# A change to a kernel

A Trainium2 kernel in raw Bass. Each change is traced through the code before it is run; then its result is given, and at the end why.

## The inputs

From the reference program:

~~~python
D_MODEL = 1024
BATCH = 1
SEQ = 512
DEPTH = 2
D_MIX = D_MODEL
DN_HEADS = 4
DN_DK = 128
DN_DV = 128
DN_CONV = 4
DN_CHUNK = 64
DN_WIDTH = DN_HEADS * DN_DV
DN_KEY_WIDTH = DN_HEADS * DN_DK
GLA_HEADS = 4
GLA_DK = 64
GLA_DV = 128
GLA_GATE_RANK = 16
GLA_TAU = 16.0
GLA_CHUNK = 16
GLA_WIDTH = GLA_HEADS * GLA_DV
GLA_KEY_WIDTH = GLA_HEADS * GLA_DK
IN_SIZES = (DN_KEY_WIDTH, DN_KEY_WIDTH, DN_WIDTH,
            DN_WIDTH,
            DN_HEADS, DN_HEADS,
            GLA_KEY_WIDTH, GLA_KEY_WIDTH, GLA_WIDTH,
            GLA_WIDTH,
            GLA_GATE_RANK)
D_IN_PROJ = 3 * 512 + 512 + 4 + 4 + 256 + 256 + 512 + 512 + 16
DEEPNORM_ALPHA = (2.0 * DEPTH) ** 0.25
DEEPNORM_BETA = (8.0 * DEPTH) ** -0.25
NORM_EPS = 1e-6
N_MIXERS = 3
BLOCK = 128
EPS = 1e-6
NEG = -1e30
SB_HEADS = 16
SB_HEAD_DIM = 64
DIL_GROUPS = ((128, 1), (512, 4), (2048, 16))
DIL_HEADS = 8
DIL_HEAD_DIM = 64
N_BUCKETS = 32
BUCKET_MAX_DIST = 2048
MLA_HEADS = 16
MLA_Q_RANK = 384
def setup_inputs(seed=0):
    out = dict(first_inputs(seed))
    for name, value in second_inputs(seed + 1).items():
        if name != "x":
            out[name + "_2"] = value
    return out
def setup_inputs(seed=0):
    import zlib
    import numpy as np
    out = dict(_drawn_inputs(seed))
    spreads = {}
    factors = {'gla_gate_b': 3.691, 'dn_norm_g': 7.785, 'gla_norm_g': 8.0}
    for name, (base, spread) in spreads.items():
        noise = np.random.default_rng([zlib.crc32(name.encode()), seed]).standard_normal(out[name].shape)
        drawn = base * np.exp(spread * noise) if base else spread * noise
        out[name] = __import__('jax').numpy.asarray(drawn.astype(out[name].dtype))
    for name, factor in factors.items():
        out[name] = (out[name] * factor).astype(out[name].dtype)
    return out
~~~

## The kernel

This version passes the check below. Parts that the changes do not touch are left out, as marked.

~~~python
import math
from collections import Counter, namedtuple
from contextlib import ExitStack, contextmanager
import numpy as np
import concourse.bass as bass
from concourse import mybir
F32 = mybir.dt.float32
F32R = mybir.dt.float32r
I32 = mybir.dt.int32
ALU = mybir.AluOpType
ACT = mybir.ActivationFunctionType
AX_X = mybir.AxisListType.X
P = 128
T = 512
D = 1024
KD = D // P
TT = T // P
LAYERS = 2
CHUNK = 2048
# ... lines 20 to 26 left out
OUT_CHUNKS = 4
HYBRID_CHUNKS = PROJ_CHUNKS + OUT_CHUNKS
SB_HEADS = 16
SB_CHUNKS = 12
DIL_HEADS = 8
# ... lines 32 to 54 left out
ROW_TILE = 32
ROW_TILES = P // ROW_TILE
# ... lines 57 to 64 left out
K_IDENT, K_ONES, K_NEGTRI, K_NEGONES, K_SPREAD = [P * n for n in range(5)]
# ... lines 66 to 107 left out
def sbuf(nc, name, shape, dtype):
    NAMES[name] += 1
    return nc.sbuf_tensor(f"{name}_{NAMES[name]}", shape, dtype)
@contextmanager
def phase(nc, *names, landed=()):
    stack = ExitStack()
    NAMES["phase"] += 1
    sems = {n: stack.enter_context(nc.semaphore(f"{n}_{NAMES['phase']}")) for n in names}
    for s in USED:
        nc.sync.sem_clear(s)
    for held in HELD:
        held.close()
    yield named(**sems)
    HELD[:] = [stack]
    USED[:] = [*sems.values(), *landed]
# ... lines 123 to 132 left out
def groups(eng, first, end, total, body):
    if first == 0:
        body(0)
        first = 1
# ... lines 137 to 147 left out
class Stream:
    def __init__(self, k, weights, base, chunks, cols, pieces, inputs, source, ahead, ready=0):
        self.ahead, self.next_landed = ahead, k.next_landed
        self.ready = ready
        self.raw, self.whi, self.wlo = k.raw, k.whi, k.wlo
        self.landed = k.landed
        self.weights, self.base, self.chunks, self.cols = weights, base, chunks, cols
# ... lines 155 to 158 left out
    def load(self, sp, s, between=None):
# ... lines 160 to 175 left out
        if self.ahead is not None:
            weights, index, cols = self.ahead
# ... lines 178 to 180 left out
    def input_high(self, act, s, first=0, end=None):
# ... lines 182 to 188 left out
    def input_low(self, dve, s, first=0, end=None):
# ... lines 190 to 193 left out
    def low(self, dve, s, c, u):
        dve.wait_ge(s.high, c + 1 - self.ready)
        dve.tensor_tensor(self.wlo[:, u, 0:self.cols], self.raw[:, u, 0:self.cols],
                          self.whi[:, u, 0:self.cols].bitcast(F32), ALU.subtract).then_inc(s.split, 1)
# ... lines 198 to 224 left out
    def feature_tile(self, pe, out, u, block0, blocks, k0, start, stop, split=None):
# ... lines 226 to 252 left out
    def products(self, pe, s, i, ps, freed=None, per_tile=1):
# ... lines 254 to 262 left out
    def token_products(self, pe, s, i, ps, tokens=None):
# ... lines 264 to 279 left out
def hybrid_projections(nc, k, layer, h, gla):
    ps, par, con, x = k.ps, h.par, k.con, k.x
# ... lines 282 to 287 left out
    with operands(nc, k, KD), ExitStack() as stack, phase(
# ... lines 289 to 320 left out
        with nc.Block() as block:
# ... lines 322 to 335 left out
            def _(pe):
                def pair(j):
# ... lines 338 to 348 left out
                    for hd in range(HEADS):
                        rows = slice(64 * (hd % 2), 64 * (hd % 2) + 64)
# ... lines 351 to 389 left out
                def small_rows(tiles):
                    for j in tiles:
                        if layer == 0 and j % (KD // 2) == 0:
                            pe.wait_ge(k.x_landed[j // (KD // 2)], 16)
                        part = slice(ROW_TILE * (j % ROW_TILES), ROW_TILE * (j % ROW_TILES + 1))
# ... lines 395 to 760 left out
def delta_gates(nc, k, h, a):
    ps, par, con = k.ps, h.par, k.con
    ident, incl = con[:, K_IDENT:K_IDENT + P], k.hcon[:, H_INCL:H_INCL + P]
    q, kk, v = h.qkv[:, 0:4], h.qkv[:, 4:8], h.qkv[:, 8:12]
    with ExitStack() as stack, phase(
# ... lines 766 to 774 left out
        with nc.Block() as block:
# ... lines 776 to 821 left out
            def _(pool):
                for n in range(HEADS):
                    pool.wait_ge(s.decay, n + 1)
                    pool.affine_select(out=decay[:, :, n], in_=decay[:, :, n], compare_op=ALU.is_ge, fill=0.0, base=0,
                                       pattern=[[0, TT], [1, P]], channel_multiplier=-1).then_inc(s.masked, 1)
# ... lines 827 to 878 left out
def solve(nc, k, layer, h, a):
    ps, con = k.ps, k.con
# ... lines 881 to 886 left out
    with ExitStack() as stack, phase(
# ... lines 888 to 904 left out
        with nc.Block() as block:
# ... lines 906 to 983 left out
            def _(dve):
                def first(t):
# ... lines 986 to 989 left out
                def update(n, t):
                    dve.wait_ge(s.both, 4 * (n - 1) + t + 1)
                    if n == last:
                        xu, new = xt[0:half, t, :, half:], both_bank(t, 1)[0:half, :, half:]
                    elif n == mid:
                        lo, hi = halves(0)
                        xl = x[hi, t, :, lo]
                        dve.tensor_tensor(xl, xl, both_bank(t, 0)[hi, :, lo], ALU.subtract).then_inc(s.inv, 1)
# ... lines 998 to 1000 left out
                        xu, new = xt[lo, t, :, hi], both_bank(t, 1)[lo, :, hi]
                    else:
                        xl = lower(x[:, t], n)
                        dve.tensor_tensor(xl, xl, lower(both_bank(t, 0), n), ALU.subtract).then_inc(s.inv, 1)
                        xu, new = upper(xt[:, t], n), upper(both_bank(t, 1), n)
                    dve.tensor_tensor(xu, xu, new, ALU.subtract).then_inc(s.inv_t, 1)
# ... lines 1007 to 1020 left out
def scans(nc, k, h, a, gla, squares):
    ps = k.ps
    with ExitStack() as stack, phase(nc, "zero", "carried", "rest", "solved", "values", "out", "out_copy", "added", "state",
# ... lines 1024 to 1026 left out
        end = TT - 1
        def bank(n):
            return ps[:, n].rearrange("p (h i) -> p h i", h=HEADS)
        with nc.Block() as block:
            @block.tensor
            def _(pe):
# ... lines 1033 to 1047 left out
                for t in range(TT):
# ... lines 1049 to 1074 left out
                    if t >= 1:
                        pe.wait_ge(s.out_copy, t)
# ... lines 1077 to 1083 left out
            def _(dve):
                dve.memset(gst[:], 0.0).then_inc(s.zero, 1)
                for t in range(TT):
                    if t:
                        dve.wait_ge(s.carried, t)
                        dve.tensor_tensor(z[:], a.vb[:, t], bank(0), ALU.subtract).then_inc(s.rest, 1)
                    if t == end:
                        break
                    old, new = states[t % 2], states[(t + 1) % 2]
                    dve.wait_ge(s.added, t + 1)
                    if t == 0:
                        dve.tensor_copy(new[:], bank(2)).then_inc(s.state, 1)
                    else:
                        dve.wait_ge(s.out, t)
                        for hd in range(HEADS):
                            dve.scalar_tensor_tensor(new[:, hd], old[:, hd], a.elast[:, hd, t:t + 1], bank(2)[:, hd],
                                                     ALU.mult, ALU.add).then_inc(s.state, 1)
                    dve.wait_ge(s.gla_added, t + 1)
                    if t == 0:
                        dve.wait_ge(s.zero, 1)
                        for y in range(2):
                            rows = slice(64 * y, 64 * y + 64)
                            dve.tensor_copy(gst.rearrange("p (f y) i -> p y f i", y=2)[rows, y],
                                            bank(4).rearrange("p (f y) i -> p y f i", y=2)[rows, y]).then_inc(s.gla_state, 1)
                        continue
                    dve.wait_ge(s.gla_out, t + 1)
                    for hd in range(HEADS):
                        rows = slice(64 * (hd % 2), 64 * (hd % 2) + 64)
# ... lines 1112 to 1115 left out
            def _(act):
                for t in range(TT):
# ... lines 1118 to 1122 left out
                    act.copy(h.qkv[:, 0:HEADS, t * P:(t + 1) * P], bank(3)).then_inc(s.out_copy, 1)
# ... lines 1124 to 1134 left out
def norms_and_output(nc, k, layer, h, squares):
    ps, con, par, x = k.ps, k.con, h.par, k.x
# ... lines 1137 to 1139 left out
    with operands(nc, k, KD), ExitStack() as stack, phase(
# ... lines 1141 to 1143 left out
        before = stack.enter_context(sbuf(nc, "residual_back", [P, KD, T], F32))
# ... lines 1145 to 1149 left out
        with nc.Block() as block:
# ... lines 1151 to 1188 left out
            def _(act):
                def inverse(j):
# ... lines 1191 to 1195 left out
                    act.activation(inv[:, j % 4], inv[:, j % 4], ACT.Exp, scale=-0.5).then_inc(s.inv_norm, 1)
# ... lines 1197 to 1220 left out
                act.activation(k.norm[:, 1], rest, ACT.Exp, scale=-0.5).then_inc(s.deviation, 1)
            @block.gpsimd
            def _(pool):
# ... lines 1224 to 1227 left out
                pool.tensor_tensor(some, x[:, 0], x[:, 1], ALU.add).then_inc(s.first_sum, 1)
# ... lines 1229 to 1241 left out
            def _(dve):
# ... lines 1243 to 1256 left out
                for tile in range(early):
                    dve.wait_ge(s.made, tile + 1)
                    dve.scalar_tensor_tensor(x[:, tile], before[:, tile], ALPHA, ps[:, tile],
                                             ALU.mult, ALU.add).then_inc(s.freed, 1)
# ... lines 1261 to 1264 left out
                def centred(tile):
                    if tile < early:
                        dve.tensor_tensor(x[:, tile], x[:, tile], middle, ALU.subtract).then_inc(s.centred, 1)
# ... lines 1268 to 1270 left out
                    dve.tensor_tensor(x[:, tile], before[:, tile], ps[:, tile], ALU.add).then_inc(s.centred, 1)
                def left_over(tile):
                    dve.tensor_tensor(x[:, tile], x[:, tile], k.norm[:, 0], ALU.subtract).then_inc(s.left_over, 1)
# ... lines 1274 to 1291 left out
                dve.scalar_tensor_tensor(rest, ps[:, 2], 1.0 / D, some, ALU.mult, ALU.subtract).then_inc(s.variance, 1)
# ... lines 1293 to 1299 left out
def add_squares(eng, s, sq, total, tiles=KD):
    for tile in range(1, tiles):
# ... lines 1302 to 1304 left out
        eng.tensor_tensor(total[:], total[:] if tile > 1 else sq[:, 0], sq[:, tile % 3], ALU.add).then_inc(s.added, 1)
def total_of_squares(pe, k, s, ready):
    ones = k.con[:, K_ONES:K_ONES + P]
# ... lines 1308 to 1311 left out
def inverse_root(act, k, ready, log_done, done, out=None):
    act.wait_ge(ready, 1)
    act.activation(k.norm[:, 0], k.ps[:, 7], ACT.Ln, bias=k.con[:, K_EPS:K_EPS + 1], scale=1.0 / D).then_inc(log_done, 1)
    act.wait_ge(log_done, 1)
    act.activation(k.norm[:, 0] if out is None else out, k.norm[:, 0], ACT.Exp, scale=-0.5).then_inc(done, 1)
def output_product(nc, k, weights, base, source, out, ahead):
    ps = k.ps
    chunks, per, banks = OUT_CHUNKS, 2, 4
    with operands(nc, k, KD), ExitStack() as stack, phase(
            nc, *GEMM, "square", "added", "out_sum", "inv_ln", "inv_out", "next_high", "next_low", landed=k.landed) as s:
        sq = stack.enter_context(sbuf(nc, "squares", [P, 3, T], F32))
        st = Stream(k, weights, base, chunks, CHUNK, per, KD, source, ahead)
        with nc.Block() as block:
# ... lines 1325 to 1328 left out
            def _(act):
                st.high(act, s, 0, 0)
                st.input_high(act, s)
                for c in range(1, chunks + 2):
                    if c < chunks:
                        st.high(act, s, c, c % 2)
                    elif c == chunks:
                        st.next_high(act, s)
                    if c >= 2:
                        for tile in range(per * (c - 2), per * (c - 1)):
# ... lines 1339 to 1348 left out
            def _(dve):
                st.low(dve, s, 0, 0)
                st.input_low(dve, s)
                for c in range(chunks):
# ... lines 1353 to 1356 left out
                    for n in range(per):
                        tile = per * c + n
# ... lines 1359 to 1364 left out
            def _(pe):
                st.wake(pe)
                for c in range(chunks):
                    pe.wait_ge(s.split, c + 1)
                    for n in range(per):
                        tile = per * c + n
# ... lines 1371 to 1375 left out
def hybrid_layer(nc, k, layer):
    with ExitStack() as stack:
        def sb(name, shape):
            return stack.enter_context(sbuf(nc, name, shape, F32))
# ... lines 1380 to 1384 left out
        with ExitStack() as inner:
            def sb2(name, shape):
                return inner.enter_context(sbuf(nc, name, shape, F32))
# ... lines 1388 to 1400 left out
def t5_buckets(dist):
    exact = N_BUCKETS // 2
    d = np.maximum(dist, 1).astype(np.float32)
    large = exact + (np.log(d / np.float32(exact)) / np.float32(math.log(BUCKET_MAX_DIST / exact))
                     * np.float32(N_BUCKETS - exact)).astype(np.int32)
    return np.where(dist < exact, dist, np.minimum(large, N_BUCKETS - 1))
def bucket_onehots():
    out = np.zeros((N_BUCKETS + 1, DIL_GROUPS, 384), np.float32)
    for g, rate in enumerate(DIL_RATES):
# ... lines 1410 to 1416 left out
def rms_norm(nc, k, m, gain, store):
    ps, x = k.ps, k.x
    ident = k.con[:, K_IDENT:K_IDENT + P]
    by_pool, by_tensor, by_vector = (0, 2, 4, 5), (1, 3, 6), (7,)
    with phase(nc, "scaled", "scaled_in_bank", "summed", "done", "done_act", "done_pool", "stored") as s:
        with nc.Block() as block:
            @block.sync
            def _(sp):
                for tiles, done in ((by_pool, s.done_pool), (by_vector, s.done)):
                    for n, j in enumerate(tiles):
# ... lines 1427 to 1430 left out
            def _(pe):
                for n, j in enumerate(by_tensor):
                    pe.matmul(ps[:, n], ident, x[:, j], start=True, stop=False)
                for n, j in enumerate(by_tensor):
# ... lines 1435 to 1437 left out
            def _(act):
                for n, j in enumerate(by_tensor):
# ... lines 1440 to 1444 left out
            def _(dve):
                for j in range(KD):
                    g = k.second[:, C_GAIN + gain * KD + j:C_GAIN + gain * KD + j + 1]
                    if j in by_vector:
# ... lines 1449 to 1451 left out
                        dve.tensor_tensor(x[:, j], x[:, j], ps[:, 4], ALU.add).then_inc(s.done, 1)
# ... lines 1453 to 1455 left out
            def _(pool):
                for j in by_pool:
                    pool.wait_ge(s.scaled, j + 1)
                    pool.tensor_tensor(x[:, j], x[:, j], m[:, j], ALU.add).then_inc(s.done_pool, 1)
def stick_projections(nc, k, squares, qk, v):
    ps, con, x = k.ps, k.con, k.x
    ones, eps, ident = con[:, K_ONES:K_ONES + P], con[:, K_EPS:K_EPS + 1], con[:, K_IDENT:K_IDENT + P]
# ... lines 1463 to 1467 left out
    with operands(nc, k, KD), ExitStack() as stack, phase(
            nc, *GEMM, "v_freed", "left_over", "scaled_x", "new_x", "square", "added", "x_sum", "inv_ln", "inv_norm", "turned", "column", landed=k.landed) as s:
        inv = stack.enter_context(sbuf(nc, "inverse_rms", [P, T], F32))
        col = stack.enter_context(sbuf(nc, "inverse_columns", [P, TT], F32))
# ... lines 1472 to 1474 left out
        with nc.Block() as block:
# ... lines 1476 to 1479 left out
            def _(pe):
                def freed(tile):
# ... lines 1482 to 1484 left out
                    elif last >= 0:
# ... lines 1486 to 1522 left out
            def _(act):
# ... lines 1524 to 1537 left out
                act.activation(inv[:], inv[:], ACT.Exp, scale=-0.5).then_inc(s.inv_norm, 1)
# ... lines 1539 to 1551 left out
            def _(dve):
                def evacuate(tile):
                    dve.wait_ge(s.made, tile + 1)
                    if tile < KD:
                        dve.scalar_tensor_tensor(qk[:, tile], bank(tile), 64 ** -0.5, inv[:], ALU.mult, ALU.mult) \
                            .then_inc(s.freed, 1)
                    else:
                        dve.tensor_tensor(qk[:, tile], bank(tile), inv[:], ALU.mult).then_inc(s.freed, 1)
                def in_low(j):
                    dve.wait_ge(s.new_x, j + 1)
                    dve.wait_ge(s.in_hi, j + 1)
                    dve.scalar_tensor_tensor(k.alo[:, j], x[:, j], gain(j), k.ahi[:, j].bitcast(F32), ALU.mult,
                                             ALU.subtract).then_inc(s.in_lo, 1)
                for j in range(KD):
                    if j >= 3:
                        dve.wait_ge(s.left_over, j - 2)
                    dve.tensor_tensor(x[:, j], x[:, j], k.norm[:, 1], ALU.mult).then_inc(s.scaled_x, 1)
                    if j + 3 < KD:
                        dve.tensor_tensor(x[:, j + 3], x[:, j + 3], k.norm[:, 0], ALU.subtract).then_inc(s.left_over, 1)
                    if j >= 1:
                        in_low(j - 1)
                    if j == 2:
                        st.low(dve, s, 1, 1)
                in_low(KD - 1)
                st.low(dve, s, 2, 0)
                dve.wait_ge(s.inv_norm, 1)
                for c in range(first_v):
                    if c >= 2:
                        st.low(dve, s, c + 1, (c + 1) % 2)
                    evacuate(2 * c)
                    evacuate(2 * c + 1)
                    if c == 4:
                        dve.wait_ge(s.turned, 1)
                        dve.tensor_copy(col[:], ps[:, 6].rearrange("p (t i) -> p t i", t=TT)[:, :, 0]).then_inc(s.column, 1)
                for c in range(first_v + 1, SB_CHUNKS):
                    st.low(dve, s, c, c % 2)
            @block.gpsimd
            def _(pool):
                for j in range(1, KD):
                    pool.wait_ge(s.square, j + 1)
                    if j > 1:
                        pool.wait_ge(s.added, j - 1)
                    pool.tensor_tensor(k.total[:], k.total[:] if j > 1 else squares[:, 0], squares[:, j], ALU.add) \
# ... lines 1595 to 1614 stand in the diff
                for g, w in enumerate(BIAS_WIDTH):
                    rows = bass.AP(k.bias_rows.tensor, g * DIL_HEADS * 384, [[384, DIL_HEADS], [0, P], [1, w]])
                    sp.dma_start(k.bias_by_row[g], rows).then_inc(s.bias_repeated, 16)
                sp.wait_ge(s.bias_repeated, 16 * DIL_GROUPS)
# ... lines 1619 to 1658 stand in the diff
                    if u >= 1:
                        values(u - 1)
                    if u + 3 < n_units:
                        scores(u + 3)
# ... lines 1663 to 1710 stand in the diff
                    if u >= 1:
# ... lines 1712 to 1738 stand in the diff
def feed_forward(nc, k, layer, m, ahead):
    ps, con, x = k.ps, k.con, k.x
    ones, eps = con[:, K_ONES:K_ONES + P], con[:, K_EPS:K_EPS + 1]
    taps = k.second[:, C_FTAP:C_FTAP + 2 * 3 * 2 * KF].rearrange("p (l w y c) -> p l w y c", l=2, w=3, y=2)
    bias = k.second[:, C_FBIAS:C_FBIAS + 2 * 2 * KF].rearrange("p (l y c) -> p l y c", l=2, y=2)
    half_chunks = DOWN_BLOCKS + KD
    chunks = 2 * half_chunks
    down_cols = DOWN_BLOCKS * P
    banks = 6
    catch_up = 5
    def is_up(c):
        return c % half_chunks < DOWN_BLOCKS
    def tiles_before(c):
        return sum(2 if is_up(m) else 1 for m in range(c))
    def gain(which, j):
        at = C_GAIN + (4 * layer + which) * KD + j
        return k.second[:, at:at + 1]
    with operands(nc, k, KD), ExitStack() as stack, phase(
            nc, "split", "high", "made", "freed", "in_hi", "in_lo", "x_sum", "x_ln", "inv_x", "scaled",
            "new_x", "x_square", "x_added", "first_half", "tap", "conv", "silu", "product", "h_hi", "h_lo", "square", "added",
            "out_sum", "inv_ln", "inv_out", "next_high", "next_low",
            landed=k.landed) as s:
        def sb(name, shape, dtype=F32):
            return stack.enter_context(sbuf(nc, name, shape, dtype))
        ahi, alo, raw, whi, wlo = k.ahi, k.alo, k.raw, k.whi, k.wlo
        hhi, hlo = sb("hidden_high", [P, DOWN_BLOCKS, T], F32R), sb("hidden_low", [P, DOWN_BLOCKS, T], F32R)
        up = sb("up_scaled", [P, 2, 2, T])
        y = sb("conv", [P, 2, 2, T])
        sq = up.rearrange("p a y t -> p (a y) t")
        inv_x = sb("inverse_rms", [P, T])
        def x_square(j):
            return (up if j < 4 else y)[:, j // 2 % 2, j % 2]
        def load(sp, c):
            if c > 2:
                sp.wait_ge(s.split, c - 2)
            if c >= chunks:
                weights, index, cols = ahead
                sp.dma_start(raw[:, c % 2, 0:cols], weights[index + c - chunks]).then_inc(k.next_landed[c % 2], 16)
            elif is_up(c):
# ... lines 1778 to 1782 left out
        def high(act, c):
            if c >= chunks:
                return
            if c == 1:
                act.wait_ge(k.landed[1], 16)
                act.copy(whi[:, 1, HALF:], raw[:, 1, HALF:]).then_inc(s.high, 1)
# ... lines 1789 to 1793 left out
            act.copy(whi[:, c % 2, 0:cols], raw[:, c % 2, 0:cols]).then_inc(s.high, 1)
        def low(dve, c):
            if c >= chunks:
                return
            if c == 1:
                dve.wait_ge(s.high, 1)
                dve.tensor_tensor(wlo[:, 1, HALF:], raw[:, 1, HALF:], whi[:, 1, HALF:].bitcast(F32),
                                  ALU.subtract).then_inc(s.split, 1)
                return
            cols = CHUNK if is_up(c) else down_cols
            dve.wait_ge(s.high, c)
            dve.tensor_tensor(wlo[:, c % 2, 0:cols], raw[:, c % 2, 0:cols], whi[:, c % 2, 0:cols].bitcast(F32),
                              ALU.subtract).then_inc(s.split, 1)
        def products(pe, q, c, block, hi, lo, start, stop):
            u = c % 2
            out = ps[:, q % banks]
            wh, wl = whi[:, u, block * P:(block + 1) * P], wlo[:, u, block * P:(block + 1) * P]
# ... lines 1811 to 1813 left out
        with nc.Block() as block:
# ... lines 1815 to 1819 left out
            def _(pe):
# ... lines 1821 to 1824 left out
                def down_block(c, b):
# ... lines 1826 to 1828 left out
                    elif c == chunks - 1 and b == KD - 1:
                        mm.then_inc(s.first_half, 1)
                for _ in range(WAKE):
                    pe.matmul(ps[:, 6], ones, con[:, 0:T], start=True, stop=True)
# ... lines 1833 to 1839 left out
                for c in range(2, chunks):
# ... lines 1841 to 1852 left out
                    elif at >= DOWN_BLOCKS + 2:
# ... lines 1854 to 1856 left out
                    elif at == DOWN_BLOCKS:
# ... lines 1858 to 1871 left out
            def _(act):
# ... lines 1873 to 1883 left out
                act.activation(inv_x[:], inv_x[:], ACT.Exp, scale=-0.5).then_inc(s.inv_x, 1)
# ... lines 1885 to 1890 left out
                for c in range(chunks):
                    half, at = c // half_chunks, c % half_chunks
                    q = tiles_before(c)
                    if is_up(c):
# ... lines 1895 to 1906 left out
                        elif c >= 5:
# ... lines 1908 to 1910 left out
                    else:
                        j = at - DOWN_BLOCKS
                        high(act, c + 2)
                        if c == chunks - 1 and ahead is not None:
                            act.wait_ge(k.next_landed[0], 16)
                            act.wait_ge(s.made, tiles_before(c))
                            act.copy(whi[:, 0], raw[:, 0]).then_inc(s.next_high, 1)
                            act.wait_ge(k.next_landed[1], 16)
                            act.wait_ge(s.first_half, 1)
                            act.copy(whi[:, 1, 0:HALF], raw[:, 1, 0:HALF]).then_inc(s.next_high, 1)
                        elif c == chunks - 1:
# ... lines 1922 to 1932 left out
            def _(pool):
                pool.wait_ge(s.split, 1)
                for j in range(1, KD):
# ... lines 1936 to 1938 left out
                    pool.tensor_tensor(k.total[:], k.total[:] if j > 1 else x_square(0), x_square(j), ALU.add) \
# ... lines 1940 to 1943 left out
            def _(dve):
                def in_low(j):
                    dve.wait_ge(s.in_hi, j + 1)
                    dve.scalar_tensor_tensor(alo[:, j], x[:, j], gain(2, j), ahi[:, j].bitcast(F32), ALU.mult,
                                             ALU.subtract).then_inc(s.in_lo, 1)
                for j in range(KD):
# ... lines 1950 to 1954 left out
                    dve.tensor_tensor(x[:, j], x[:, j], m[:, j], ALU.add).then_inc(s.new_x, 1)
# ... lines 1956 to 1965 left out
                def conv(n, yy):
                    dve.wait_ge(s.tap, 2 * n + yy + 1)
                    for back in (1, 2):
                        if back == 2:
                            dve.wait_ge(s.conv, 4 * n + 2 * yy + 1)
                        dve.scalar_tensor_tensor(y[:, n % 2, yy, back:], up[:, n % 2, yy, 0:T - back],
                                                 taps[:, layer, 2 - back, yy, n:n + 1], y[:, n % 2, yy, back:],
                                                 ALU.mult, ALU.add).then_inc(s.conv, 1)
                def h_low(n):
                    dve.wait_ge(s.h_hi, n + 1)
                    dve.tensor_tensor(hlo[:, n % DOWN_BLOCKS], y[:, n % 2, 0], hhi[:, n % DOWN_BLOCKS].bitcast(F32),
                                      ALU.subtract).then_inc(s.h_lo, 1)
                for c in range(chunks):
                    half, at = c // half_chunks, c % half_chunks
                    q = tiles_before(c)
                    if is_up(c):
# ... lines 1982 to 1989 left out
                        elif c >= 6:
# ... lines 1991 to 2004 left out
                    else:
                        j = at - DOWN_BLOCKS
                        low(dve, c + 1)
                        if c == chunks - 1 and ahead is not None:
                            dve.wait_ge(s.next_high, 1)
                            dve.tensor_tensor(wlo[:, 0], raw[:, 0], whi[:, 0].bitcast(F32), ALU.subtract) \
# ... lines 2011 to 2014 left out
                        else:
                            dve.tensor_tensor(m[:, j], m[:, j], ps[:, q % banks], ALU.add).then_inc(s.freed, 1)
                if ahead is not None:
                    dve.wait_ge(s.next_high, 2)
                    dve.tensor_tensor(wlo[:, 1, 0:HALF], raw[:, 1, 0:HALF], whi[:, 1, 0:HALF].bitcast(F32), ALU.subtract) \
# ... lines 2020 to 2022 left out
EARLY_UNITS = 2
# ... lines 2024 to 2026 left out
def unit_scores(pe, out, q, kk, unit):
    g, t, h0, heads, keys = unit
    for hd in range(h0, h0 + heads):
        rows = slice(64 * (hd % 2), 64 * (hd % 2) + 64)
        at = (hd - h0) // 2 * keys * P
        f = 4 * g + hd // 2
        mm = pe.matmul(out[:, hd % 2, at:at + keys * P], q[rows, f, t * P:(t + 1) * P],
                       kk[rows, f, (t + 1 - keys) * P:(t + 1) * P], start=True, stop=True)
# ... lines 2035 to 2046 left out
    return act.activation(x, x, ACT.Exp, bias=top[:, TT * g + t, hd:hd + 1], accum_out=total[:, TT * g + t, hd:hd + 1])
def dilated_projections(nc, k, m, inv, squares, q, kk, v, tables, sc, top, total):
    ps, con, x = k.ps, k.con, k.x
# ... lines 2050 to 2060 left out
    with operands(nc, k, KD), ExitStack() as stack, phase(
            nc, *GEMM, "v_freed", "x_sum", "inv_ln", "inv_x", "scaled", "new_x", "square", "added",
            "turned", "column", "table", "scores", "half", "biased", "exp", landed=k.landed) as s:
        units = dilated_units()[:EARLY_UNITS]
# ... lines 2065 to 2068 left out
        with nc.Block() as block:
            @block.sync
            def _(sp):
                for c in range(2, DIL_CHUNKS + 2):
# ... lines 2073 to 2079 left out
                    if c == 6:
                        sp.wait_ge(s.new_x, KD)
                        for g, w in enumerate(BIAS_WIDTH):
                            width = 2 * P if g == 0 else P
# ... lines 2084 to 2087 left out
            def _(pe):
# ... lines 2089 to 2118 left out
                for g in range(DIL_GROUPS):
                    for u in range(2):
                        st.split(pe, s, first_v + 2 * g + u)
                        if g == DIL_GROUPS - 1:
# ... lines 2123 to 2126 left out
                            unit_scores(pe, ps[:, 6:8], q, kk, units[u]).then_inc(s.scores, 1)
# ... lines 2128 to 2135 left out
            def _(act):
# ... lines 2137 to 2147 left out
                act.activation(inv, inv, ACT.Exp, scale=-0.5).then_inc(s.inv_x, 1)
# ... lines 2149 to 2151 left out
                for g in range(DIL_GROUPS):
                    st.high(act, s, first_v + 2 * g + 1, 1)
                    if g == DIL_GROUPS - 1:
                        for n, unit in enumerate(units):
                            act.wait_ge(s.biased, n + 1)
                            for hd in range(unit[2], unit[2] + unit[3]):
                                unit_exp(act, sc[:, n], top, total, unit, hd).then_inc(s.exp, 1)
# ... lines 2159 to 2166 left out
            def _(dve):
                def in_low(j):
                    dve.wait_ge(s.in_hi, j + 1)
                    dve.scalar_tensor_tensor(k.alo[:, j], x[:, j], gain(4, j), k.ahi[:, j].bitcast(F32), ALU.mult,
                                             ALU.subtract).then_inc(s.in_lo, 1)
# ... lines 2172 to 2181 left out
                for j in range(KD):
# ... lines 2183 to 2187 left out
                    dve.tensor_tensor(x[:, j], x[:, j], m[:, j], ALU.add).then_inc(s.new_x, 1)
# ... lines 2189 to 2206 left out
                for n, unit in enumerate(units):
# ... lines 2208 to 2210 left out
                    for y in range(2):
                        dve.tensor_tensor(dst[:, y], ps[:, 6 + y].rearrange("p (h w) -> p h w", h=heads // 2), tab[:, y],
                                          ALU.add).then_inc(s.half, 1)
# ... lines 2214 to 2225 left out
def group_weights(k):
    flat = k.norm[:].rearrange("p a t -> p (a t)")
    n = TT * DIL_HEADS
    def part(at, groups):
        return flat[:, at * n:(at + groups) * n].rearrange("p (g t h) -> p g t h", g=groups, t=TT)
    return named(first=flat[:, 0:2 * n].rearrange("p (t y h) -> p t y h", t=TT, y=2), low=part(2, 1)[:, 0], den=part(3, 1)[:, 0],
                 e=part(4, DIL_GROUPS), prod=part(4 + DIL_GROUPS, DIL_GROUPS), w0=part(4 + 2 * DIL_GROUPS, 1)[:, 0])
def dilated_scores(nc, k, q, kk, v, tables, num, stats, early, top, total):
    ps, con = k.ps, k.con
    ident = con[:, K_IDENT:K_IDENT + P]
    units = dilated_units()
    n_units = len(units)
    tiles = [n for n, (g, t, h0, heads, _) in enumerate(units) if h0 + heads == DIL_HEADS]
    with ExitStack() as stack, phase(
            nc, "scores", "half", "biased", "exp", "turned", "turned_read", "out", "out_copy", "classed", "step", "group_exp") as s:
        w = group_weights(k)
        first, low, den, e, prod = w.first, w.low, w.den, w.e, w.prod
# ... lines 2243 to 2254 left out
        with nc.Block() as block:
            @block.tensor
            def _(pe):
                def scores(n):
# ... lines 2259 to 2261 left out
                    unit_scores(pe, ps[:, b:b + 2], q, kk, units[n]).then_inc(s.scores, 1)
                def turn(n):
                    if n >= EARLY_UNITS:
                        pe.wait_ge(s.exp, exps(n + 1))
# ... lines 2266 to 2272 left out
                def values(n):
# ... lines 2274 to 2276 left out
                    if tile_of(n) >= 2:
                        pe.wait_ge(s.out_copy, tile_of(n) - 1)
# ... lines 2279 to 2299 left out
            def _(dve):
                def bias(n):
# ... lines 2302 to 2306 left out
                    for y in range(2):
                        dve.tensor_tensor(dst[:, y], ps[:, b + y].rearrange("p (h w) -> p h w", h=heads // 2), tab[:, y],
                                          ALU.add).then_inc(s.half, 1)
# ... lines 2310 to 2334 left out
                dve.wait_ge(s.exp, exps(n_units))
# ... lines 2336 to 2343 left out
            def _(act):
# ... lines 2345 to 2348 left out
                def copy_out(n):
                    g, t = units[n][0:2]
                    act.wait_ge(s.out, n + 1)
                    act.copy(num[:, TT * g + t], ps[:, 6 + tile_of(n) % 2]).then_inc(s.out_copy, 1)
# ... lines 2353 to 2360 left out
def dilated_output(nc, k, num, out, ahead):
    ps, con = k.ps, k.con
# ... lines 2363 to 2366 left out
    with operands(nc, k, TT), ExitStack() as stack, phase(
# ... lines 2368 to 2378 left out
        with nc.Block() as block:
# ... lines 2380 to 2383 left out
            def _(pe):
                for t in range(TT):
                    rows = slice(32 * t, 32 * t + 32)
# ... lines 2387 to 2390 left out
                for m, n in enumerate(order):
                    g, t = n // TT, n % TT
                    pe.wait_ge(s.scaled, m + 1)
                    for f in range(TT):
                        dst = ps[:, f, t * P:(t + 1) * P] if g == 0 else by_class(ps[:, f], rate)[:, t]
                        mm = pe.matmul(dst, num[:, n, f * P:(f + 1) * P], ident, start=m == 0, stop=m == len(order) - 1,
                                       skip_group_check=True)
# ... lines 2398 to 2452 left out
def second_block(nc, k, out_t):
    def sb(name, shape, where):
        return where.enter_context(sbuf(nc, name, shape, F32))
    with ExitStack() as both:
        num = sb("numerators", [P, DIL_GROUPS * TT, T], both)
        m, k.total, k.last_square = num[:, 0:KD], num[:, KD], num[:, KD + 1]
        with ExitStack() as mixer:
            o = sb("stick_out", [P, KD, T], mixer)
            with ExitStack() as inner:
                v = sb("stick_v", [P, TT, D], inner)
                qk = sb("stick_qk", [P, 2 * KD, T], inner)
# ... lines 2464 to 2482 left out
def start(nc, k, x_t, w_stream, layer_params, gate_w2, second_params, rel_bias, bucket_onehot, consts):
# ... lines 2484 to 2486 left out
    k.bias_rows = nc.dram_tensor("bias_rows", (DIL_GROUPS, DIL_HEADS, 384), F32, kind="Internal").ap()
    with ExitStack() as stack, phase(nc, "biases", "ones", "rows", "copied") as s:
        rb = stack.enter_context(sbuf(nc, "bias_by_bucket", [N_BUCKETS + 1, DIL_GROUPS * DIL_HEADS], F32))
        onehot = stack.enter_context(sbuf(nc, "bucket_onehot", [N_BUCKETS + 1, DIL_GROUPS, 384], F32))
        rows = k.first_rows
# ... lines 2492 to 2521 left out
def program(nc, x_t, w_stream, w_down, layer_params, gate_w2, second_params, rel_bias, bucket_onehot, consts, out_t):
# ... lines 2523 to 2525 left out
    with ExitStack() as stack:
# ... lines 2527 to 2530 left out
        k.con, k.x, k.raw = sb("constants", [P, N_SHARED]), sb("residual", [P, KD, T]), sb("weights_raw", [P, 2, CHUNK])
        k.second = sb("second_parameters", [P, N_SECOND])
        k.whi = stack.enter_context(sbuf(nc, "weights_high", [P, 2, CHUNK], F32R))
        k.wlo = stack.enter_context(sbuf(nc, "weights_low", [P, 2, CHUNK], F32R))
        k.norm = sb("mean_and_inverse", [P, 2, T])
        k.ps = stack.enter_context(nc.psum_tensor("psum", [P, 8, T], F32))
        k.landed, k.next_landed = [[stack.enter_context(nc.semaphore(f"weights_landed_{n}_{u}")) for u in range(2)]
# ... lines 2538 to 2551 left out
def feature_chunks(w):
    kt, n = w.shape[0] // P, w.shape[1]
    per = CHUNK // (kt * P)
# ... lines 2555 to 2560 left out
def paired_chunks(a, b):
    tiles = [w.reshape(KD, P, -1, P).transpose(2, 1, 0, 3) for w in (a, b)]
# ... lines 2563 to 2605 left out
~~~

## The check

Each version is built for the chip and then run in the instruction-level simulator with its race detector on. The run must end, and the outputs must be finite and agree with the reference within bounds. A version can fail by a data race, a semaphore race, a deadlock, NaN or inf, wrong values, a read of memory that it has not written, or a refusal by the build. The simulator fills memory that was never written with NaN and refuses most reads of bytes that still belong to an earlier tile.

## Change 1, to the kernel above

~~~diff
--- before.py
+++ after.py
@@ -1595,20 +1595,27 @@
                         .then_inc(s.added, 1)
 def stick_attention(nc, k, qk, v, out):
     ps, con = k.ps, k.con
-    negtri, negones = con[:, K_NEGTRI:K_NEGTRI + P], con[:, K_NEGONES:K_NEGONES + P]
-    pairs = SB_HEADS // 2
-    units = [(p, jt) for p in range(pairs) for jt in reversed(range(TT))]
+    pairs, per = SB_HEADS // 2, 3
+    units = [(p, n) for p in range(pairs) for n in range(per)]
     n_units = len(units)
-    with ExitStack() as stack, phase(nc, "z", "capped", "exp", "log", "softplus", "masked", "later", "sums", "weights",
-                                     "kept", "out", "out_copy", "bias_repeated") as s:
+    width = (3 * P, 3 * P, 4 * P)
+    blocks = (((3, 0, P), (2, P, 3 * P)), ((1, 0, 3 * P),), ((0, 0, 4 * P),))
+    earlier = (((0, 0, P, 2 * P),),
+               ((0, P, 3 * P, P), (0, 0, P, 2 * P)),
+               ((1, 0, 3 * P, P), (0, P, 3 * P, 2 * P), (0, 0, P, 3 * P)))
+    with ExitStack() as stack, phase(nc, "z", "capped", "exp", "log", "softplus", "masked", "high", "low", "sums", "weights",
+                                     "kept", "out", "out_copy", "signs", "bias_repeated") as s:
         zc = stack.enter_context(sbuf(nc, "z_capped", [P, 3, 2, T], F32))
         softp = stack.enter_context(sbuf(nc, "softplus", [P, 2, 2, T], F32))
-        later = stack.enter_context(sbuf(nc, "later_keys", [P, 2, 2, T], F32))
         w = stack.enter_context(sbuf(nc, "weights", [P, 2, 2, T], F32))
+        signs = stack.enter_context(sbuf(nc, "minus_ones", [P, 2 * P], F32R))
+        negtri, negones = signs[:, 0:P], signs[:, P:2 * P]
+        parts = [x.rearrange("p u c -> p (u c)") for x in (k.whi, k.wlo)]
         def zbank(u):
             return ps[:, 2 * (u % 3):2 * (u % 3) + 2]
-        def made_later(u):
-            return (TT - 1) * (u // TT) + min(u % TT, TT - 1)
+        def part(x, p, n):
+            first = 2 * 3 * P * (2 * n + p % 2 if n < 2 else 4)
+            return x[:, first:first + 2 * width[n]].rearrange("p (y i) -> p y i", y=2)
         with nc.Block() as block:
             @block.sync
             def _(sp):
@@ -1619,40 +1626,49 @@
             @block.tensor
             def _(pe):
                 def scores(u):
-                    p, jt = units[u]
+                    p, n = units[u]
                     if u >= 3:
                         pe.wait_ge(s.weights, u - 2)
-                    for y in range(2):
-                        rows = slice(64 * y, 64 * y + 64)
-                        mm = pe.matmul(zbank(u)[:, y, jt * P:], qk[rows, 8 + p, jt * P:(jt + 1) * P],
-                                       qk[rows, p, jt * P:], start=True, stop=False, skip_group_check=True)
+                    for m, (jt, first, end) in enumerate(blocks[n]):
+                        for y in range(2):
+                            rows = slice(64 * y, 64 * y + 64)
+                            mm = pe.matmul(zbank(u)[:, y, first:end], qk[rows, 8 + p, jt * P:(jt + 1) * P],
+                                           qk[rows, p, jt * P:], start=m == 0, stop=False, skip_group_check=True)
                     mm.then_inc(s.z, 1)
                 def sums(u):
-                    p, jt = units[u]
-                    pe.wait_ge(s.softplus, u + 1)
-                    pe.wait_ge(s.masked, u + 1)
-                    if jt < TT - 1:
-                        pe.wait_ge(s.later, 2 * made_later(u))
+                    p, n = units[u]
+                    if n == 0:
+                        pe.wait_ge(s.low, u + 1)
+                    else:
+                        pe.wait_ge(s.softplus, u + 1)
+                    for of, first, end, to in earlier[n]:
+                        for y in range(2):
+                            for x in parts:
+                                pe.matmul(zbank(u)[:, y, to:to + end - first], negones, part(x, p, of)[:, y, first:end],
+                                          start=False, stop=False, skip_group_check=True)
+                    if n:
+                        pe.wait_ge(s.low, u + 1)
                     for y in range(2):
-                        if jt < TT - 1:
-                            pe.matmul(zbank(u)[:, y, (jt + 1) * P:], negones, later[:, u % 2, y, (jt + 1) * P:],
-                                      start=False, stop=False, skip_group_check=True)
-                        mm = pe.matmul(zbank(u)[:, y, jt * P:], negtri, softp[:, u % 2, y, jt * P:],
+                        pe.matmul(zbank(u)[:, y, 0:width[n]], negtri, part(parts[0], p, n)[:, y],
+                                  start=False, stop=False, skip_group_check=True)
+                        mm = pe.matmul(zbank(u)[:, y, 0:width[n]], negtri, part(parts[1], p, n)[:, y],
                                        start=False, stop=True, skip_group_check=True)
                     mm.then_inc(s.sums, 1)
                 def values(u):
-                    p, jt = units[u]
+                    p, n = units[u]
                     pe.wait_ge(s.kept, u + 1)
-                    if jt == TT - 1 and p >= 2:
+                    if n == 0 and p >= 2:
                         pe.wait_ge(s.out_copy, p - 1)
-                    for y in range(2):
-                        hd = 2 * p + y
-                        mm = pe.matmul(ps[64 * y:64 * y + 64, 6 + p % 2, jt * P:], v[:, jt, hd * 64:hd * 64 + 64],
-                                       w[:, u % 2, y, jt * P:], start=jt == TT - 1, stop=jt == 0,
-                                       skip_group_check=True)
+                    for jt, first, end in blocks[n]:
+                        for y in range(2):
+                            hd = 2 * p + y
+                            mm = pe.matmul(ps[64 * y:64 * y + 64, 6 + p % 2, jt * P:], v[:, jt, hd * 64:hd * 64 + 64],
+                                           w[:, u % 2, y, first:end], start=jt == TT - 1, stop=jt == 0,
+                                           skip_group_check=True)
                     mm.then_inc(s.out, 1)
                 for u in range(3):
                     scores(u)
+                pe.wait_ge(s.signs, 1)
                 for u in range(n_units + 1):
                     if u < n_units:
                         sums(u)
@@ -1663,48 +1679,54 @@
             @block.vector
             def _(dve):
                 def cap(u):
-                    jt = units[u][1]
+                    n = units[u][1]
                     dve.wait_ge(s.z, u + 1)
                     if u >= 3:
                         dve.wait_ge(s.log, u - 2)
                         dve.wait_ge(s.softplus, u - 2)
-                    dve.tensor_scalar(zc[:, u % 3, :, jt * P:], zbank(u)[:, :, jt * P:], 40.0, None, ALU.min) \
+                    dve.tensor_scalar(zc[:, u % 3, :, 0:width[n]], zbank(u)[:, :, 0:width[n]], 40.0, None, ALU.min) \
                         .then_inc(s.capped, 1)
                 def softplus(u):
-                    jt = units[u][1]
+                    n = units[u][1]
                     dve.wait_ge(s.log, u + 1)
                     if u >= 2:
-                        dve.wait_ge(s.sums, u - 1)
-                        dve.wait_ge(s.later, 2 * made_later(u - 1))
-                    dve.tensor_tensor(softp[:, u % 2, :, jt * P:], zbank(u)[:, :, jt * P:], zc[:, u % 3, :, jt * P:],
-                                      ALU.max).then_inc(s.softplus, 1)
+                        dve.wait_ge(s.high, u - 1)
+                        dve.wait_ge(s.low, u - 1)
+                    dve.tensor_tensor(softp[:, u % 2, :, 0:width[n]], zbank(u)[:, :, 0:width[n]],
+                                      zc[:, u % 3, :, 0:width[n]], ALU.max).then_inc(s.softplus, 1)
+                def low(u):
+                    p, n = units[u]
+                    dve.wait_ge(s.high, u + 1)
+                    dve.tensor_tensor(part(parts[1], p, n), softp[:, u % 2, :, 0:width[n]],
+                                      part(parts[0], p, n).bitcast(F32), ALU.subtract).then_inc(s.low, 1)
                 def copy_out(p):
-                    dve.wait_ge(s.out, TT * (p + 1))
+                    dve.wait_ge(s.out, per * (p + 1))
                     dve.tensor_copy(out[:, p], ps[:, 6 + p % 2]).then_inc(s.out_copy, 1)
+                dve.tensor_copy(signs[:], con[:, K_NEGTRI:K_NEGTRI + 2 * P]).then_inc(s.signs, 1)
                 cap(0)
                 cap(1)
                 for u in range(n_units):
                     softplus(u)
                     if u + 2 < n_units:
                         cap(u + 2)
-                    if u >= 5 and (u - 5) % TT == 0:
-                        copy_out((u - 5) // TT)
+                    low(u)
+                    if u >= per + 1 and (u - per - 1) % per == 0:
+                        copy_out((u - per - 1) // per)
                 copy_out(pairs - 1)
             @block.scalar
             def _(act):
                 def logs(u):
-                    jt = units[u][1]
-                    z = zc[:, u % 3, :, jt * P:]
+                    z = zc[:, u % 3, :, 0:width[units[u][1]]]
                     act.wait_ge(s.capped, u + 1)
                     act.activation(z, z, ACT.Exp).then_inc(s.exp, 1)
                     act.wait_ge(s.exp, u + 1)
                     act.activation(z, z, ACT.Ln, bias=con[:, K_ONE:K_ONE + 1]).then_inc(s.log, 1)
                 def weights(u):
-                    jt = units[u][1]
+                    n = units[u][1]
                     act.wait_ge(s.sums, u + 1)
                     if u >= 2:
                         act.wait_ge(s.out, u - 1)
-                    act.activation(w[:, u % 2, :, jt * P:], zbank(u)[:, :, jt * P:], ACT.Exp).then_inc(s.weights, 1)
+                    act.activation(w[:, u % 2, :, 0:width[n]], zbank(u)[:, :, 0:width[n]], ACT.Exp).then_inc(s.weights, 1)
                 for u in range(n_units + 1):
                     if u < n_units:
                         logs(u)
@@ -1712,27 +1734,22 @@
                         weights(u - 1)
             @block.gpsimd
             def _(pool):
-                def keep(x, jt):
-                    d = x[:, :, jt * P:(jt + 1) * P]
+                def keep(x, n):
+                    tiles = len(blocks[n])
+                    d = x[:, :, 0:tiles * P].rearrange("p y (b i) -> p y b i", b=tiles)
                     return pool.affine_select(out=d, in_=d, compare_op=ALU.is_gt, fill=0.0, base=0,
-                                              pattern=[[0, 2], [1, P]], channel_multiplier=-1)
+                                              pattern=[[0, 2], [0, tiles], [1, P]], channel_multiplier=-1)
                 for u in range(n_units + 1):
                     if u < n_units:
-                        jt = units[u][1]
+                        p, n = units[u]
                         pool.wait_ge(s.softplus, u + 1)
-                        keep(softp[:, u % 2], jt).then_inc(s.masked, 1)
+                        keep(softp[:, u % 2], n).then_inc(s.masked, 1)
+                        if n < 2 and p >= 2:
+                            pool.wait_ge(s.sums, per * (p - 1))
+                        elif n == 2 and p:
+                            pool.wait_ge(s.sums, per * p)
                         pool.wait_ge(s.masked, u + 1)
-                        if u >= 1:
-                            pool.wait_ge(s.sums, u)
-                        new, old = later[:, (u + 1) % 2], later[:, u % 2]
-                        if jt == TT - 1:
-                            pool.tensor_copy(new[:, :, jt * P:], softp[:, u % 2, :, jt * P:]).then_inc(s.later, 2)
-                        elif jt > 0:
-                            pool.wait_ge(s.later, 2 * made_later(u))
-                            pool.tensor_copy(new[:, :, jt * P:(jt + 1) * P], softp[:, u % 2, :, jt * P:(jt + 1) * P]) \
-                                .then_inc(s.later, 1)
-                            pool.tensor_tensor(new[:, :, (jt + 1) * P:], old[:, :, (jt + 1) * P:],
-                                               softp[:, u % 2, :, (jt + 1) * P:], ALU.add).then_inc(s.later, 1)
+                        pool.tensor_copy(part(parts[0], p, n), softp[:, u % 2, :, 0:width[n]]).then_inc(s.high, 1)
                     if u >= 1:
                         pool.wait_ge(s.weights, u)
                         keep(w[:, (u - 1) % 2], units[u - 1][1]).then_inc(s.kept, 1)
~~~

### Trace

1. The diff in order.
- Hunk 1, setup: four units per pair become three, so `n_units` goes from 32 to 24. Tables `width`, `blocks` and `earlier` appear. Semaphores `later` leaves; `high`, `low` and `signs` arrive. SBUF `later_keys` leaves and `minus_ones` (F32R, 256 columns) arrives. `k.whi` and `k.wlo` become scratch through `part`.
- Hunk 2, PE: `scores`, `sums` and `values` use the packed columns of `zbank` (banks 0-5) and banks 6-7.
- Hunk 3, DVE and ACT: widths change, `low(u)` and the signs copy are added, and the `copy_out` schedule and the softplus waits change.
- Hunk 4, Pool: `keep` covers several tiles, a copy to the high part replaces the running sum, and new waits on `sums` appear.

2. Do the packed columns mean the same things? Unit 0 holds key tile 3 against query 3 in 0:128, and key tile 2 against queries 2,3 in 128:384. Unit 1 holds key 1 against queries 1,2,3 in 0:384. Unit 2 holds key 0 against queries 0..3 in 0:512.
- `earlier[0]`: source 0:128 (k3,q3) goes to 256 (k2,q3).
- `earlier[1]`: source 128:384 (k2,q2,q3) goes to 128 (q2,q3); source 0:128 goes to 256 (q3).
- `earlier[2]`: unit 1's 0:384 (q1..q3) goes to 128; unit 0's 128:384 goes to 256 (q2,q3); 0:128 goes to 384 (q3).
All later keys are counted once, for the right queries. The index question closes on these tables.

3. Matmul shapes. For `scores` the right sides `qk[rows, p, jt * P:]` are 128, 256, 384 and 512 wide, equal to `end - first`. For `values` the output `jt * P:` equals `w[..., first:end]` in each case. Every `zbank` y-slice is 512 fp32, one bank.

4. PSUM bits in `scores`. `start=m == 0` clears the whole bank of y over all four quadrants and writes 0:128. Then m=1 with start False writes 128:384, where the bits are clear, so it overwrites. The Trainium skill's PSUM page states that `first_mm` clears the bits of the whole 2 KiB bank and that a clear bit means overwrite. Could row tiles collide? Row half y always writes bank y of the pair, so the two row halves stay in different banks. The negones and negtri products with start False then find set bits and add. No product reads or writes past `width[n]` of its unit.

5. Bits in `values`. Key 3 with start True clears the bank over the two quadrants of `64 * y`. Key 2 overwrites columns 256:384 and adds to 384:512. Key 1 and key 0 extend in the same way. y=0 and y=1 are on different quadrants. Unit order 0,1,2 keeps the key order 3,2,1,0. Correct.

6. Masks. `keep` for n=0 has tiles=2 and covers 0:128 (k3,q3) and 128:256 (k2,q2), both diagonal blocks. For n=1 and 2, tiles=1 covers 0:128, which is (k1,q1) and (k0,q0). Pattern `[[0, 2], [0, tiles], [1, P]]` matches dims y, b, i. Three free dims beside the partition fit the 4-D tensor layout, and the operand is in SBUF.

7. Bounds of `part`. The conditional expression covers the whole bracket: slots are 0,1 for n=0, 2,3 for n=1, and 4 for n=2. Slot size is 768, so slots 0..3 fill 0:3072; slot 4 takes 3072 plus 1024, ending at 4096. `k.whi` flattened is 2*2048 = 4096. It fits exactly. SBUF: `later_keys` gives back 8 KiB and signs take 1 KiB, so space shrinks.

8. Does anyone need `whi`/`wlo` across this phase? The following `output_product` begins with `st.high(act, s, 0, 0)` and `st.low(dve, s, 0, 0)`, and `ready` defaults to 0, so it rebuilds both from `raw`. `stick_projections` has no `next_high` or `next_low` in its names beyond `GEMM`, and `output_product` names these besides `GEMM`. Weights for the next phase arrive in `raw`, which is not reused. The body of `second_block` is left out, so its exact calls are not checked.

9. Signs. `K_NEGTRI` is 256 and `K_NEGONES` 384, adjacent, so one copy of 256 columns brings both. `pe.wait_ge(s.signs, 1)` stands before the first `sums`. Values 0 and -1 lose nothing in F32R. Both operands of the new products are F32R; the score products stay F32.

10. First read of the parts. n=0: PE waits `low >= u+1`; `low(u)` waited `high >= u+1`; Pool raised it after `masked >= u+1`. For u=1, PE waits `softplus >= 2`, then reads unit 0's parts, already covered by sums(0)'s wait `low >= 1`. It then waits `low >= 2` for its own part. For u=2 the same holds with slots of units 0 and 1. The early negones product writes `zbank(u)` only after softplus(u) read it.

11. Reuse of the parts. p=2,n=0 (u=6) overwrites pair 0's slot 0; Pool waits `sums >= 3*(2-1) = 3`, which is sums(0..2), every reader of pair 0. p=2,n=1 (u=7) likewise. n=2,p=1 (u=5) waits `sums >= 3`, and sums(2) was the sole reader of slot 4. Last: p=7,n=2 (u=23) waits 21, sums(20). DVE's low write follows `high`, so it inherits this order. DVE's own read of the old high part was done before those sums.

12. `softp` reuse. softplus(u) at u=2 waits `high >= 1` and `low >= 1`: Pool's copy and DVE's subtract of unit 0 are complete. PE no longer reads `softp`, so dropping its wait on `sums` leaves no reader. Mask write precedes copy through `masked`.

13. `zc`, `w` and `zbank` reuse. cap(3) waits log 1 and softplus 1. weights(2) waits `out >= 1`, values(0). scores(3) waits `weights >= 1`. DVE's reads of `zbank(0)` came before sums(0). All indices agree with unit counts, not with TT.

14. Is there a cycle? At DVE trip u, softplus(u) needs logs(u), which needs cap(u) from trip u-2. cap(u+2) needs scores(u+2), issued at PE trip u-1 after sums(u-1) and values(u-2). sums(u-1) needs low(u-1), done in trip u-1. values(u-2) needs Pool's trip u-1, whose high copy needs only softplus(u-1) and old sums, and whose second half needs weights(u-2). scores(u+2) needs weights(u-1), which ACT issues after logs(u). Then low(u) needs Pool's high(u), which needs softplus(u) and Pool's trip u-1 finished. Nothing waits on a later DVE step. For u=0, scores(0..2) are unconditional.

15. Output copies. DVE calls at u=4,7,...,22 for p=0..6, then p=7 at the end. copy_out(0) at u=4 waits `out >= 3`; values(2) is in PE trip 3, which needs low(3), already issued. values(6) waits `out_copy >= 1`, reached at DVE trip 4. The last wait is 24, the total of increments on `out`.

16. Legality and precision. Pool reads and writes only SBUF. Would an F32R output from Pool be rounded as on ACT? The Trainium skill does not say. If rounded, `low` holds the remainder, so high plus low keeps the sum near fp32. DVE's low has two SBUF inputs, both starting at partition 0, so the quadrant hang does not arise. Removed `later` waits leave no user of that semaphore.

17. Weighing. No ordering gap, index fault or cycle was found. The riskiest new access is Pool's overwrite of the single slot 4 in `k.whi`, closed by `pool.wait_ge(s.sums, per * p)`. What remains is the F32R write by Pool and the unseen calls around the phase. The forecast is a pass.

Verdict before the run: it passes the check (chance of passing: 85 in 100).

### Result

The version passed the check. It also gave the right result on a Trainium2 chip.

## Why change 1 passed

A near version failed with a data race:

~~~text
PsumBankConflict: PSUM bank conflict (core 0): PE WRITE(psum) and the earlier DVE READ(psum) both use PSUM bank 2, partitions 0-31, and nothing orders them: the earlier instruction is DVE instruction #636 and engine PE is only synchronized with DVE instructions through #635.
Prior Instruction I-8747 : DVE TensorTensor wait:S[log_13]>=2 out=[dt.float32@softplus_1_set+1024:[[2048, 128], [512, 2], [1, 384]]] in=[dt.float32@psum_set+1024:[[4096, 128], [512, 2], [1, 384]], dt.float32@z_capped_1_set+1024:[[3072, 128], [512, 2], [1, 384]]] op=AluOpType.max  update:S[softplus_13]++1
[cut]
~~~

From that version to this one:

~~~diff
--- before.py
+++ after.py
@@ -1640,4 +1640,6 @@
                     if n == 0:
                         pe.wait_ge(s.low, u + 1)
+                    else:
+                        pe.wait_ge(s.softplus, u + 1)
                     for of, first, end, to in earlier[n]:
                         for y in range(2):
~~~

The place most easily broken is the PSUM write made early in `sums(u)`. For `n` of 1 or 2, the `negones` products add earlier units' parts into `zbank(u)` before PE reaches `pe.wait_ge(s.low, u + 1)`. DVE's `softplus(u)` still has to read that bank pair. The line that orders them is `pe.wait_ge(s.softplus, u + 1)` in the `else:` branch. Unit 0 of each pair needs only `low`, since `low(u)` waits for `high`, which Pool raises after `softplus` and the mask.

The near version lacks just that `else:` wait. Its message names a DVE TensorTensor with `ALU.max`, waiting `log_13`>=2, reading 384 columns of `psum_set+1024`. That is `softplus(1)` on `zbank(1)`, banks 2 and 3. PE was synchronized only through #635, likely `low(0)`, the DVE instruction just before `softplus(1)`. The PE writer is likely the first `negones` product of `sums(1)`.

The deciding rule comes from the message: a PE write and a DVE read of one bank must be ordered. The PSUM skill page supports it: the hardware does not arbitrate such accesses, and they must be guarded by semaphore per bank and quadrant. The near version was not run on a chip.

The trace in hindsight. The forecast was right. Step 10 decided it: it has PE wait `softplus >= 2` for unit 1 and says the early product writes `zbank(u)` "only after softplus(u) read it", the exact order the near version lost. Step 17 ranked slot 4 of `k.whi` as riskiest; its guard, `per * p`, recounts correctly (3 at unit 5, 21 at unit 23).

Step 8 rested on the left-out body of `second_block` and of the stream's methods, and step 9 took the constants' values from their names. The result settles that these, the F32R write by Pool doubted in step 16, and the scratch use of `k.whi` and `k.wlo` do no harm here.

To carry over. When a change moves accumulating matmuls ahead of the wait for their own unit's data, check that PE still waits for every other engine's read of that PSUM bank, separately from the waits for the operands.
